# A change to a kernel

A Trainium2 kernel in raw Bass. Each change is traced through the code before it is run; then its result is given, and at the end why.

## The inputs

From the reference program:

~~~python
D_MODEL = 1024
BATCH = 1
SEQ = 1024
DEPTH = 1
DEC_BATCH = 8
DEC_SEQ = 1
PAST_LEN = 2048
PAGE_SIZE = 128
H_A = 4
HD_A = 64
G_B = 4
CHUNK_B = 128
W_B = 256
H_C = 4
HD_C = 64
DILATED_PAIRS = ((128, 1), (512, 4), (2048, 16))
WINDOW_C = 2048
N_BUCKETS = 32
MAX_DIST = 2048
POOL_WINDOWS = (2, 4, 8, 16)
G_D = 4
C_D = 64
POOL_BUF = 15
N_BRANCH = 4
MIX_W = 256
Q_BLOCK = 128
D_IN = 3 * H_A * HD_A + H_A + 2 * W_B + 3 * H_C * HD_C + G_D * C_D
N_EXPERTS = 16
N_GROUPS = 4
TOP_K = 2
D_EXPERT = 256
ALPHA = (2 * DEPTH) ** 0.25
BETA = (8 * DEPTH) ** -0.25
LN_EPS = 1e-5
NEG_INF = -1e30
kernel_name = 'hybrid_fox_gmlp_dilated_pool_moe_step'
~~~

The reference program's inputs, by name, type and shape:

~~~text
x_prompt: float32 [1, 1024, 1024]
x_sample: float32 [8, 1, 1024]
cache_k_a: float32 [1, 160, 128, 4, 64]
cache_v_a: float32 [1, 160, 128, 4, 64]
cache_logf_a: float32 [1, 160, 128, 4]
state_k_c: float32 [1, 8, 2048, 4, 64]
state_v_c: float32 [1, 8, 2048, 4, 64]
state_pool_d: float32 [1, 8, 15, 256]
page_table: int32 [8, 16]
w_in: float32 [1, 1024, 2308]
b_forget: float32 [1, 4]
sgu_ln_g: float32 [1, 256]
sgu_ln_b: float32 [1, 256]
w_spatial: float32 [1, 4, 128, 128]
b_spatial: float32 [1, 4, 128]
t5_table: float32 [32, 4]
w_pool: float32 [1, 4, 64, 64]
pool_scale: float32 [1, 256]
w_gate: float32 [1, 1024, 4096]
b_gate: float32 [1, 4, 1024]
w_branch: float32 [1, 4, 256, 1024]
w_out: float32 [1, 1024, 1024]
ln1_g: float32 [1, 1024]
ln1_b: float32 [1, 1024]
w_router: float32 [1024, 16]
b_router: float32 [16]
w1: float32 [1, 16, 1024, 256]
w3: float32 [1, 16, 1024, 256]
w2: float32 [1, 16, 256, 1024]
ln2_g: float32 [1, 1024]
ln2_b: float32 [1, 1024]
~~~

## The kernel

This version passes the check below. Parts that the changes do not touch are left out, as marked.

~~~python
import math
from contextlib import ExitStack
import numpy as np
import concourse.bass as bass
from concourse import mybir
F32 = mybir.dt.float32
F32R = mybir.dt.float32r
I32 = mybir.dt.int32
U32 = mybir.dt.uint32
ALU = mybir.AluOpType
ACT = mybir.ActivationFunctionType
AX = mybir.AxisListType
P = 128
D = 1024
KD = D // P
SEQ = 1024
NT = SEQ // P
# ... lines 18 to 22 left out
H = 4
HD = 64
W = 256
NE = 16
# ... lines 27 to 49 left out
def build(nc, a):
    ctx = ExitStack()
    with ctx:
# ... lines 53 to 66 left out
        def S(name):
            name = GOES_ON.get(name, (name, 0))[0]
            if name not in sems:
                sems[name] = ctx.enter_context(nc.semaphore(name))
            return sems[name]
        def N(name, count):
            return GOES_ON[name][1] + count
        TOKB = KD * TOK * 4
        XT, OT, MT, RING = 0, TOKB, 2 * TOKB, 3 * TOKB
# ... lines 76 to 79 left out
        BI = PD + 8192
# ... lines 81 to 91 left out
        tb = at(BI, [P, H, SEQ])
# ... lines 93 to 98 left out
        ident = at(o, [P, P]); o += 512
# ... lines 100 to 117 left out
        arec = at(o, [P, 8]); o += 32
        lgb = at(o, [P, 32]); o += 128
# ... lines 120 to 123 left out
        vo = at(o, [P, NB, W])
# ... lines 125 to 127 left out
        pA, pC = at(o, [P, NB * 17 * H + 32]), at(o + 2304, [P, NB * 4 * H + 32]); o += 2304 + 640
# ... lines 129 to 137 left out
        mx = at(o, [P, P]); o += 512
        mcol = at(o, [P, 1]); o += 32
        mrow = at(o, [P, 32]); o += 128
        dsum = at(o, [P, 32]); o += 128
        drec = at(o, [P, 32]); o += 128
        ltot = at(o, [P, 32]); o += 128
        trisA = at(o, [P, P]); o += 512
        ones = at(o, [P, P]); o += 512
# ... lines 146 to 151 left out
        pbuf = [halves + [at(OT + 2 * (TOKB // 4) + o, [P, SEQ]) for o in (0, 4096)],
# ... lines 153 to 165 left out
        ps = ctx.enter_context(nc.psum_tensor("ps", [P, 8, 512], F32))
# ... lines 167 to 170 left out
        PAIRS = [(j, hp) for j in range(NT // 2) for hp in range(H // 2)]
        UNITS = [(2 * j + a_, hp) for j, hp in PAIRS for a_ in range(2)]
        WIDE = [sum(qt >= 4 for qt, _ in UNITS[:u]) for u in range(2 * len(PAIRS) + 1)]
# ... lines 174 to 184 stand in the diff
        wH = [at(PSB, [P, WM], F32R), at(RING + TOKB, [P, WM], F32R)]
        assert BI + 4608 + 8 * (WM + 1) <= TMP and 8 * WM // 2 + 512 <= 8192
# ... lines 187 to 193 stand in the diff
        wo_hi = [at(QK, [P, KD, 512], F32R), at(XT + 16384, [P, KD, 512], F32R)]
        mL = at(MT, [P, KD, TOK], F32R)
# ... lines 196 to 225 left out
        for nm, shape, dt in (("before", [P, P], F32), ("ones2", [P, P], F32), ("valid", [P, 9], F32), ("tileno", [P, OVER], F32),
                              ("brow", [P, 16], F32), ("first", [P, 16], F32), ("base", [P, 16], F32), ("token", [P, 9], F32)):
# ... lines 228 to 257 left out
        QUEUE = list(range(8))
# ... lines 259 to 261 left out
        NQ = len(QUEUE)
        assert sorted(QUEUE) == list(range(NE + OVER))
        def emit_sp2(sp):
# ... lines 265 to 276 left out
            sp.dma_start(ln1[0][:], a["ln1_g"].to_broadcast([P, D])).then_inc(S("wo"), 16)
            sp.dma_start(ln1[1][:], a["ln1_b"].to_broadcast([P, D])).then_inc(S("wo"), 16)
            merge_weights(26, 32)
            for nm in ("before", "valid", "tileno", "first", "base", "token"):
                sp.dma_start(rt[nm][:], a[nm]).then_inc(S("rc"), 16)
            sp.dma_start(rt["brow"][:], a["b_router"].to_broadcast([P, NE])).then_inc(S("rc"), 16)
# ... lines 283 to 305 left out
            def load_w13(m, src):
                half = m % 2
                sp.dma_start(w13_raw[m % 4][:].rearrange("p k n -> p (k n)"), src[:, half * 2048:(half + 1) * 2048],
                             cond=used.get(m // 2)).then_inc(S(f"w13_{m % 4}"), 16)
            def load_w2(q, src):
                sp.dma_start(w2[q % 3][:].rearrange("p k n -> p (k n)"), src, cond=used.get(q)).then_inc(S(f"w2_{q % 3}"), 16)
            def load_rows(q):
# ... lines 313 to 318 left out
                sp.dma_start(xg[:, q % 2, :], slots_of(q), cond=used.get(q)).then_inc(S(f"xg{q % 2}"), 16)
            def store_x1(s):
# ... lines 321 to 323 left out
                sp.dma_start(a["yd"][t * P:t * P + r, :], acc[0:r, s, 0:D]).then_inc(S("xd"), 16)
# ... lines 325 to 340 left out
            sp.wait_ge(S("mask"), len(BATCHES))
# ... lines 342 to 362 left out
            sp.wait_ge(S("w13l"), N("w13l", 2 * NQ))
            sp.wait_ge(S("hid"), N("hid", 2 * NQ))
            sp.dma_start(ln2[:, 0, :], a["ln2_g"].to_broadcast([P, D])).then_inc(S("ln2"), 16)
            sp.dma_start(ln2[:, 1, :], a["ln2_b"].to_broadcast([P, D])).then_inc(S("ln2"), 16)
            for u in range(2):
                sp.wait_ge(S(f"ys{u}"), 16 * (NQ // 2))
# ... lines 369 to 383 left out
        def emit_pe2(pe, mm, tr):
# ... lines 385 to 426 left out
            def batch_of(s):
                return sum(s >= b1 for _, b1 in BATCHES)
            def x1_transposes(s):
# ... lines 430 to 435 left out
                for k in range(KD):
                    m = tr(ps[:, 4 + k // 4, (k % 4) * P:(k % 4) * P + r], acc[0:r, s, k * P:(k + 1) * P], r)
                m.then_inc(S("x1tr"), 1)
# ... lines 439 to 444 stand in the diff
                m.then_inc(S("lg"), 1)
            def positions(b):
                s0, s1 = BATCHES[b]
                pe.wait_ge(S("mask"), b + 1)
                m_ = rt["chosen"][:, s0:s1, :].rearrange("p t e -> p (t e)")
                w = NE * (s1 - s0)
                mm(ps[:, 6 + b % 2, 256:256 + w], rt["before"][:], m_, start=True, stop=True)
                mm(ps[:, 6 + b % 2, 384:384 + w], rt["ones2"][:], m_, start=True, stop=True).then_inc(S("pos"), 1)
# ... lines 453 to 456 left out
            for s in range(2, NT + 1):
# ... lines 458 to 460 left out
                logits(s - 2)
                if s == 7:
# ... lines 463 to 470 stand in the diff
            def x_transposes(q):
                u = q % 2
                pe.wait_ge(S(f"xg{u}"), 16 * (q // 2 + 1))
                for half in range(2):
                    if q >= 1:
                        pe.wait_ge(S("xl"), N("xl", 2 * (q - 1) + half + 1))
                    for k in range(4):
                        m = tr(ps[:, 4 + half, k * P:(k + 1) * P], xg[:, u, (4 * half + k) * P:(4 * half + k + 1) * P])
                    m.then_inc(S("xtr"), 1)
            def hidden(q):
# ... lines 481 to 483 left out
                for half in range(2):
                    j = (2 * q + half) % 3
                    pe.wait_ge(S("xl"), N("xl", 2 * q + half + 1))
                    pe.wait_ge(S("w13l"), N("w13l", 2 * q + half + 1))
# ... lines 488 to 521 left out
        def emit_act2(act):
# ... lines 523 to 555 left out
            def scores(b):
                s0, s1 = BATCHES[b]
                act.wait_ge(S("lg"), s1)
                act.wait_ge(S("zeroed"), 2)
                for s in range(s0, s1):
                    r = rows(WORDER[s])
                    if r < P:
                        act.activation(rt["s"][0:r, s, :], ps[0:r, 6 + b % 2, s * NE:(s + 1) * NE], ACT.Sigmoid)
                        s0 = s + 1
                act.activation(rt["s"][:, s0:s1, :].rearrange("p t e -> p (t e)"), ps[:, 6 + b % 2, s0 * NE:s1 * NE], ACT.Sigmoid
                               ).then_inc(S("score"), 1)
            for s in range(NT + 1):
# ... lines 568 to 570 left out
                act.activation(rv[:, 1:2], rv[:, 0:1], ACT.Sqrt).then_inc(S("sd"), 1)
                if s + 3 <= NT:
# ... lines 573 to 579 stand in the diff
            def w13_high(m):
                if m >= 3:
                    act.wait_ge(S("hid"), N("hid", m - 2))
                act.wait_ge(S(f"w13_{m % 4}"), 16 * (m // 4 + 1))
                act.copy(w13_hi[m % 3][:].rearrange("p k n -> p (k n)"), w13_raw[m % 4][:].rearrange("p k n -> p (k n)")
                         ).then_inc(S("w13h"), 1)
            def rows_high(q):
# ... lines 587 to 589 left out
                for half in range(2):
                    act.wait_ge(S("xtr"), N("xtr", 2 * q + half + 1))
                    act.copy(xT_hi[u][:, 4 * half:4 * half + 4, :].rearrange("p k r -> p (k r)"), ps[:, 4 + half, :]
# ... lines 593 to 610 left out
            w13_high(0)
            w13_high(1)
# ... lines 613 to 621 stand in the diff
                if q + 1 < NQ:
                    silu(q + 1)
                if q + 2 < NQ:
                    rows_high(q + 2)
                    w13_high(2 * q + 5)
                out_low(q)
                if q + 1 < NQ:
# ... lines 629 to 643 left out
        def emit_dve2(dve, link, last_norm):
# ... lines 645 to 752 left out
            def choose(b):
                s0, s1 = BATCHES[b]
                n, sl = s1 - s0, slice(s0, s1)
                dve.wait_ge(S("rc"), 112)
                dve.wait_ge(S("xs0"), CLEARED)
                dve.wait_ge(S("score"), b + 1)
                link(dve.tensor_tensor(R["sel"][:, sl], R["s"][:, sl], per_expert(R["brow"][:], n), ALU.add))
                sel4 = R["sel"][:, sl].rearrange("p t (g e) -> p (t g) e", g=4)
                cho4 = R["chosen"][:, sl].rearrange("p t (g e) -> p (t g) e", g=4)
                ranks(sel4)
                link(dve.tensor_reduce(cho4, cmp[:, 0:4 * n], AX.X, ALU.add))
                link(dve.tensor_scalar(cho4, cho4, 1.5, None, ALU.is_lt))
                link(dve.tensor_tensor(R["tmp"][:, sl], R["sel"][:, sl], R["chosen"][:, sl], ALU.mult))
                link(dve.tensor_reduce(R["gsc"][:, sl].rearrange("p t g -> p (t g)"),
                                       R["tmp"][:, sl].rearrange("p t (g e) -> p (t g) e", g=4), AX.X, ALU.add))
                ranks(R["gsc"][:, sl])
                link(dve.tensor_reduce(R["gin"][:, sl], cmp[:, 0:n], AX.X, ALU.add))
                link(dve.tensor_scalar(R["gin"][:, sl], R["gin"][:, sl], 0.5, None, ALU.is_lt))
                link(dve.tensor_tensor(R["gin"][:, sl], R["gin"][:, sl], R["valid"][:, sl].rearrange("p (t o) -> p t o", o=1)
                                       .to_broadcast([P, n, 4]), ALU.mult))
                dve.tensor_tensor(cho4, cho4, R["gin"][:, sl].rearrange("p t g -> p (t g)").rearrange("p (n o) -> p n o", o=1)
                                  .to_broadcast([P, 4 * n, 4]), ALU.mult).then_inc(S("mask"), 1)
                dve.wait_ge(S("mask"), b + 1)
                link(dve.tensor_tensor(R["tmp"][:, sl], R["chosen"][:, sl], per_expert(R["first"][:], n), ALU.mult))
                link(dve.tensor_reduce(R["top"][:, sl], R["tmp"][:, sl], AX.X, ALU.max))
                link(dve.tensor_tensor(R["oh0"][:, sl], R["tmp"][:, sl], per_token(R["top"][:, sl], n), ALU.is_equal))
                link(dve.tensor_tensor(R["oh1"][:, sl], R["chosen"][:, sl], R["oh0"][:, sl], ALU.subtract))
                link(dve.tensor_tensor(R["gate"][:, sl], R["s"][:, sl], R["chosen"][:, sl], ALU.mult))
                link(dve.tensor_reduce(R["gsum"][:, sl], R["gate"][:, sl], AX.X, ALU.add))
                link(dve.tensor_tensor(R["gate"][:, sl], R["gate"][:, sl], R["oh0"][:, sl], ALU.mult))
                link(dve.tensor_reduce(R["g0"][:, sl], R["gate"][:, sl], AX.X, ALU.add))
                link(dve.tensor_scalar(R["grec"][:, sl], R["gsum"][:, sl], 1e-30, ALPHA, ALU.max, ALU.mult))
                link(dve.reciprocal(R["grec"][:, sl], R["grec"][:, sl]))
                link(dve.tensor_tensor(R["gsum"][:, sl], R["gsum"][:, sl], R["g0"][:, sl], ALU.subtract))
                link(dve.tensor_tensor(R["g0"][:, sl], R["g0"][:, sl], R["gsum"][:, sl], ALU.subtract))
                dve.tensor_tensor(acc[:, sl, D], R["g0"][:, sl], R["grec"][:, sl], ALU.mult)
                dve.tensor_tensor(acc[:, sl, D + 1], R["gsum"][:, sl], R["grec"][:, sl], ALU.mult)
                link(dve.tensor_copy(acc[:, sl, D + 2], R["top"][:, sl]))
            def place(b):
# ... lines 792 to 795 left out
                total = ps[:, 6 + b % 2, 384:384 + NE * n].rearrange("p (t e) -> p t e", e=NE)
# ... lines 797 to 800 left out
                link(dve.tensor_tensor(R["near"][:, sl], R["rank"][:, sl], per_expert(R["base"][:], n), ALU.add))
                link(dve.scalar_tensor_tensor(R["tmp"][:, sl], R["over"][:, sl], 1e6, R["near"][:, sl], ALU.mult, ALU.add))
                pick(R["tmp"], R["slotS"], sl)
                dve.sem_inc(S("near"), 1)
# ... lines 805 to 810 left out
            def overflow():
                ne = R["pre"][:, NT + 1, :]
                link(dve.tensor_scalar(R["nt"][:], ne, P + 0.5, None, ALU.is_gt))
                for m in range(2, 9):
                    link(dve.scalar_tensor_tensor(R["nt"][:], ne, m * P + 0.5, R["nt"][:], ALU.is_gt, ALU.add))
                link(dve.tensor_copy(R["inc"][:, 0, :], R["nt"][:]))
                cur = 0
                for d in (1, 2, 4, 8):
                    dve.tensor_copy(R["inc"][:, 1 - cur, 0:d], R["inc"][:, cur, 0:d])
                    link(dve.tensor_tensor(R["inc"][:, 1 - cur, d:16], R["inc"][:, cur, d:16], R["inc"][:, cur, 0:16 - d], ALU.add))
                    cur = 1 - cur
                inc = R["inc"][:, 0, :]
                link(dve.tensor_tensor(cmp16[:], per_expert(inc, OVER), per_token(R["tileno"][:], OVER), ALU.is_le))
                link(dve.tensor_reduce(R["te"][:], cmp16[:], AX.X, ALU.add))
                link(dve.tensor_scalar(R["tei"][:, 0:OVER], R["te"][:], float(NE - 1), None, ALU.min))
                link(dve.tensor_scalar(R["tei"][:, OVER:2 * OVER], R["te"][:], NE - 0.5, None, ALU.is_lt))
                dve.tensor_scalar(R["unused"][:], R["te"][:], NE - 0.5, 1e6, ALU.is_gt, ALU.mult)
                link(dve.tensor_scalar(R["first_e"][:], R["te"][:], -1.0, float(NE), ALU.mult, ALU.add))
                dve.sem_inc(S("routed"), 1)
            def far_slots():
                inc = R["inc"][:, 0, :]
                link(dve.tensor_tensor(R["so"][:], inc, R["nt"][:], ALU.subtract))
                link(dve.tensor_scalar(R["so"][:], R["so"][:], float(P), float(NE * P - P), ALU.mult, ALU.add))
                link(dve.tensor_tensor(R["tmp"][:], R["rank"][:], per_expert(R["so"][:], NT + 1), ALU.add))
                link(dve.tensor_tensor(R["tmp"][:], R["tmp"][:], R["near"][:], ALU.subtract))
                link(dve.tensor_tensor(R["tmp"][:], R["tmp"][:], R["over"][:], ALU.mult))
                link(dve.tensor_tensor(R["near"][:], R["near"][:], R["tmp"][:], ALU.add))
                link(dve.tensor_scalar(R["tmp"][:], R["over"][:], -1e6, 1e6, ALU.mult, ALU.add))
                link(dve.tensor_tensor(R["tmp"][:], R["tmp"][:], R["near"][:], ALU.add))
                pick(R["tmp"], R["slotO"], slice(0, NT + 1))
                dve.sem_inc(S("far"), 1)
            for s in range(NT + 1):
                normed(s)
                if s + 3 <= NT:
                    merged_low(s + 3)
                if s == 5:
# ... lines 847 to 853 stand in the diff
            def w13_low(m):
                dve.wait_ge(S("w13h"), N("w13h", m + 1))
                raw, lo, hi = (w[:].rearrange("p k n -> p (k n)") for w in (w13_raw[m % 4], w13_lo[m % 3], w13_hi[m % 3]))
                dve.tensor_tensor(lo, raw, hi.bitcast(F32), ALU.subtract).then_inc(S("w13l"), 1)
            def rows_low(q):
# ... lines 859 to 863 left out
                dve.tensor_scalar(rt["to"][:, q % 8:q % 8 + 1], xg[:, u, D + 3:D + 4], 0.0 if e < NE else rt["unused"][:, e - NE:e - NE + 1],
# ... lines 865 to 867 left out
                for half in range(2):
                    dve.wait_ge(S("xh"), N("xh", 2 * q + half + 1))
                    dve.tensor_tensor(xT_lo[u][:, 4 * half:4 * half + 4, :].rearrange("p k r -> p (k r)"),
                                      ps[:, 4 + half, :],
                                      xT_hi[u][:, 4 * half:4 * half + 4, :].bitcast(F32).rearrange("p k r -> p (k r)"), ALU.subtract).then_inc(S("xl"), 1)
# ... lines 873 to 882 left out
                    dve.wait_ge(S(f"ys{u}"), 16 * (q // 2))
                dve.tensor_scalar(yo[:, u, 512:D], ps[:, 3, :], gt[:, q % 4, 1:2], None, ALU.mult).then_inc(S("yb"), 1)
# ... lines 885 to 895 stand in the diff
                if q + 1 < NQ:
                    times(q + 1)
                if q + 2 < NQ:
# ... lines 899 to 906 stand in the diff
                f = fs[0:r, s % 4]
                dve.wait_ge(S("sd"), NT + 1 + s + 2)
                link(dve.reciprocal(f[:, 4:5], f[:, 3:4]))
# ... lines 910 to 914 left out
        def emit_pool2(pool):
# ... lines 916 to 920 left out
            for b, (s0, s1) in enumerate(BATCHES):
                pool.wait_ge(S("near"), b + 1)
# ... lines 923 to 926 left out
            def add_rows(q):
                u = q % 2
                if q:
                    pool.wait_ge(S(f"ys{1 - u}"), 16 * ((q - 1) // 2 + 1))
                pool.wait_ge(S("ya"), N("ya", q + 1))
                pool.wait_ge(S("yb"), N("yb", q + 1))
                pool.indirect_dma_start(a["yd"], bass.IndirectOffsetOnAxis(rt["to"][:, q % 8:q % 8 + 1], 0), yo[:, u, :], None,
                                        bounds_check=TOK - 1, oob_is_err=False, compute_op=ALU.add).then_inc(S(f"ys{u}"), 16)
            pool.wait_ge(S("far"), 1)
# ... lines 936 to 946 stand in the diff
        def _(sp):
            sp.dma_start(ident[:], a["ident"]).then_inc(S("ident"), 16)
# ... lines 949 to 955 left out
            sp.dma_start(xT[:, :, SEQ:TOK], a["xT"][:, :, SEQ:TOK]).then_inc(S("xs"), 16)
# ... lines 957 to 964 left out
            sp.dma_start(bfb[:], a["b_forget"].to_broadcast([P, H])).then_inc(S("cst"), 16)
# ... lines 966 to 968 left out
            sp.dma_start(gbB[:, 0, :], a["sgu_ln_g"].to_broadcast([P, W])).then_inc(S("cst"), 16)
            sp.dma_start(gbB[:, 1, :], a["sgu_ln_b"].to_broadcast([P, W])).then_inc(S("cst"), 16)
# ... lines 971 to 973 left out
            sp.dma_start(swb[0:NB, 0, :], a["w_spatial_00"].to_broadcast([NB, 4])).then_inc(S("cst"), 16)
            sp.dma_start(swb[0:NB, 1, :], a["b_spatial_0"].to_broadcast([NB, 4])).then_inc(S("cst"), 16)
# ... lines 976 to 994 left out
            def self_scores(br, to):
# ... lines 996 to 999 left out
                sp.dma_start(to, there.rearrange("o (b h) -> o b h", h=H)).then_inc(S(f"selfd{br}"), 16)
# ... lines 1001 to 1012 left out
            sp.dma_start(lgb[:], a["lf_s"].rearrange("b h -> (b h)").rearrange("(o n) -> o n", o=1)
                         .to_broadcast([P, 32])).then_inc(S("lgb"), 16)
# ... lines 1015 to 1017 left out
            sp.wait_ge(S("pt_free0"), 32)
            sp.wait_ge(S("pt_free1"), 16)
# ... lines 1020 to 1025 left out
            for h in range(H):
                src = a["tb_dram"][h, P - 1:P - 1 + P * (TBW - 1)].rearrange("(p u) -> p u", u=TBW - 1)[:, 0:SEQ]
                sp.dma_start(tb[:, h, :], src).then_inc(S("tb_in"), 16)
# ... lines 1029 to 1040 left out
        def _(pe):
            mm = nc.tensor.matmul
            def tr(out, in_, n=P):
                return nc.tensor.transpose(out, in_, ident[0:n, 0:n])
# ... lines 1045 to 1091 left out
            for t in range(NT + 1):
# ... lines 1093 to 1095 left out
                for f in range(2):
                    m = tr(ps[:, 4 + t % 2, f * P:f * P + r], uv[0:r, t, f * P:(f + 1) * P], r)
                m.then_inc(S("ob_tr"), 1)
            def qk_transposes(chunk, t, base):
# ... lines 1100 to 1103 left out
                elif chunk == "qka":
                    pe.wait_ge(S("obT"), NT + 1)
                else:
                    pe.wait_ge(S("pt_free0"), 32)
                    pe.wait_ge(S("pt_free1"), 16)
                for f in range(4):
                    m = tr(ps[:, 4 + t % 2, f * P:(f + 1) * P], nat[:, t % 2, f * P:(f + 1) * P])
                m.then_inc(S(f"qk_tr_{chunk}"), 1)
            for t in TILE_ORDER[1:]:
                project("vfa", t)
            for i, t in enumerate(TILE_ORDER):
# ... lines 1115 to 1123 left out
            for h in range(H):
                for half in range(2):
# ... lines 1126 to 1132 left out
                    if n == 2:
                        mm(ps[:, 3, 0:32], ones_neg[:], lpre[:].rearrange("p t h -> p (t h)"), start=True, stop=True).then_inc(S("fb_mm"), 1)
            def attention(br, bias_ready, v_of, side, tail):
                pt_used = [32 * br, 16 * br]
                def scores(u):
                    qt, hp = UNITS[u]
                    L = P * (qt + 1)
                    if u:
                        pe.wait_ge(S("sc_free"), 32 * br + (2 * u if qt >= 4 else 2 * (u - 1)))
                    for c in range(0, L, 512):
                        e = min(L, c + 512)
                        for hh in range(2):
                            lo = 64 * hh
                            bank = 2 * hh + (c // 512 if qt >= 4 else u % 2)
                            m = mm(ps[:, bank, 0:e - c], qT[lo:lo + 64, hp, qt * P:(qt + 1) * P], kT[lo:lo + 64, hp, c:e],
                                   start=True, stop=br == 1 or e < L)
                            if br == 1 and e == L:
                                m.then_inc(S("sc"), 1)
                    if br == 0:
                        for hh in range(2):
                            bank = 2 * hh + ((L - 1) // 512 if qt >= 4 else u % 2)
                            w = (L - P) % 512
                            mm(ps[:, bank, w:w + P], ident[:], causal[:], start=False, stop=True).then_inc(S("sc"), 1)
                def transposes(u, hh):
                    qt, hp = UNITS[u]
# ... lines 1158 to 1166 stand in the diff
                    pe.wait_ge(S("rec"), 8 * br + i + 1)
                    pe.wait_ge(S("on"), 8 * br + i)
# ... lines 1169 to 1175 stand in the diff
                    if j >= 2:
                        pe.wait_ge(S("pt_free1"), 16 * br + 2 * WIDE[2 * i + 2])
                    for k in range(2 * j + 2):
                        lo = 0 if k <= 2 * j else P
                        for hh in range(2):
                            m = mm(ps[64 * hh:64 * hh + 64, 6, lo:2 * P], v_of(k, 2 * hp + hh), pT_of(br, hh)[:, k, lo:2 * P],
# ... lines 1182 to 1184 left out
                scores(0)
                for u in range(16):
                    if u < 15:
                        scores(u + 1)
# ... lines 1189 to 1194 left out
            def bias_a():
# ... lines 1196 to 1198 left out
                pe.wait_ge(S("ltot"), 1)
                mm(ps[:, 5, 0:32], trisA[:], ltot[:], start=True, stop=True).then_inc(S("lsuf"), 1)
            def tail_a():
                pe.wait_ge(S("sc_free"), 32)
# ... lines 1203 to 1218 stand in the diff
                tr(ps[:, 6, 0:P], mx[:]).then_inc(S("dmx_tr"), 1)
            def spread(br):
                pe.wait_ge(S("dmc"), br + 1)
                mm(ps[:, 6, P:P + 32], mcol[0:32, 0:1].to_broadcast([32, P]), ident[0:32, 0:32],
                   start=True, stop=True).then_inc(S("dmb"), 1)
            def total(br):
                pe.wait_ge(S("dsum"), br + 1)
                mm(ps[:, 6, 2 * P:2 * P + 32], ones[:], dsum[:], start=True, stop=True).then_inc(S("dtot"), 1)
            def values_a(s):
                b, half = s // 2, s % 2
                pe.wait_ge(S("dp"), 1)
                pe.wait_ge(S(f"vdma{s % 2}"), VD_A[s])
                if half == 0 and b >= 2:
                    pe.wait_ge(S("vo"), N("vo", b - 1))
                nr = 8 + half
                for r in range(nr):
                    a_, g = half * 8 + r, r % 4
                    w = (b * 17 + a_) * H
# ... lines 1237 to 1250 stand in the diff
                for b in range(NB):
                    for f in range(2):
                        m = mm(ps[:, bank, 384 + 2 * (NB * f + b):386 + 2 * (NB * f + b)], vo[:, b, f * P:(f + 1) * P], sel[:, 2 * f:2 * f + 2],
                               start=True, stop=True)
                m.then_inc(S("heads"), 1)
            steps = {"top_c": lambda: top(1), "spread_c": lambda: spread(1), "total_c": lambda: total(1)}
            def decode_slot(i):
                for step in SLOTS_A[i]:
                    if step in steps:
                        steps[step]()
                    else:
                        values_a(step)
            for i, t in enumerate(TILE_ORDER):
# ... lines 1264 to 1274 left out
            for g in range(4):
                if g >= 2:
                    pe.wait_ge(S("dn"), g - 1)
                col = slice(W + 64 * g, W + 64 * g + 64)
# ... lines 1279 to 1281 left out
                mm(pg[:, 0, :], bands[:, g, 0, :], vp[:, 0, col], start=True, stop=True).then_inc(S("band_mm"), 1)
            heads_out(0, 6)
            pe.wait_ge(S("dn"), 5)
            for t in range(NT + 1):
# ... lines 1286 to 1291 left out
                for f in range(2):
                    m = tr(ps[:, 4 + t % 2, f * P:f * P + r], src[:, f * P:(f + 1) * P], r)
                m.then_inc(S("d_tr"), 1)
            pe.wait_ge(S("dT"), NT + 1)
            for f in range(2):
                for c in range(3):
# ... lines 1298 to 1300 left out
                    mm(ps[:, n % 2, 0:CH], wpb[:, f, :], dT[:, f, c * CH:(c + 1) * CH],
                       start=True, stop=True).then_inc(S("po_mm"), 1)
            def bias_c():
                pe.wait_ge(S("tb_in"), 64)
# ... lines 1305 to 1314 stand in the diff
        def _(act):
            def evict(chunk, t):
# ... lines 1317 to 1375 left out
            def values_out(b):
                act.wait_ge(S("dv"), 2 * b + 2)
                act.copy(vo[:, b, :], ps[:, 2 + b % 2, 0:W]).then_inc(S("vo"), 1)
            def attention(br):
                def weights(u, hh):
                    qt, hp = UNITS[u]
                    n = 2 * u + hh
                    p_ = pbuf[br][n % 4][:, 0:P * (qt + 1)]
# ... lines 1384 to 1386 left out
                def blocks(u, hh):
                    qt, hp = UNITS[u]
                    nb = min(4, qt + 1)
                    act.wait_ge(S("pt0"), 32 * br + 2 * u + hh + 1)
# ... lines 1391 to 1397 stand in the diff
                        act.wait_ge(S("pt1"), 16 * br + 2 * WIDE[u] + hh + 1)
                        act.copy(pT_of(br, hh)[:, 4:qt + 1, P:2 * P],
                                 ps[:, 5, 0:(qt - 3) * P].rearrange("p (k r) -> p k r", r=P)).then_inc(S("pt_free1"), 1)
                weights(0, 0)
                weights(0, 1)
                for u in range(0, 16, 2):
                    weights(u + 1, 0)
                    weights(u + 1, 1)
                    blocks(u, 0)
                    blocks(u, 1)
# ... lines 1408 to 1414 stand in the diff
                        weights(u + 2, 0)
                        weights(u + 2, 1)
            def values_ready(i):
                for step in SLOTS_A[i]:
                    if step in range(1, 16, 2):
                        values_out(step // 2)
            attention(0)
            for i, t in enumerate(TILE_ORDER):
# ... lines 1423 to 1429 stand in the diff
                values_ready(9 + i)
            for n in range(6):
# ... lines 1432 to 1437 left out
            attention(1)
            emit_act2(act)
        @block.vector
        def _(dve):
            n_chain = [0]
            def link(ins):
                n_chain[0] += 1
                ins.then_inc(S("dve_chain"), 1)
                dve.wait_ge(S("dve_chain"), n_chain[0])
# ... lines 1447 to 1517 left out
            dve.tensor_tensor(ltot[:].rearrange("p (b h) -> p b h", b=NB), lfs[:, 0, :, 0, :], lfg[:, :, 0, :],
                              ALU.add).then_inc(S("ltot"), 1)
            def key_sums(s):
                b, half = s // 2, s % 2
                dve.wait_ge(S("kq"), s + 1)
                dve.tensor_reduce(sA[:, b, half * 8:half * 8 + 8, :], kq[half][:].rearrange("p r (h d) -> p r h d", h=H),
                                  AX.X, ALU.add).then_inc(S("ks"), 1)
            def key_sums_c(b):
                dve.wait_ge(S("kq"), 16 + b + 1)
                dve.tensor_reduce(sC[:, b, 0:3, :], kc[:, b % 2].rearrange("p r (h d) -> p r h d", h=H),
                                  AX.X, ALU.add).then_inc(S("ks"), 1)
# ... lines 1529 to 1559 left out
            for n in range(8):
# ... lines 1561 to 1563 left out
                dve.tensor_tensor(fb[:, n // 2, (n % 2) * 512:(n % 2) * 512 + 512].rearrange("p (t r) -> p t r", r=P),
                                  ps[:, 6 + n % 2, :].rearrange("p (t r) -> p t r", r=P),
                                  first.rearrange("p (t o) -> p t o", o=1).to_broadcast([P, 4, P]), ALU.add).then_inc(S("fb"), 1)
            def decode_out(br, bank):
                dve.wait_ge(S("heads"), N("heads", br + 1))
                for f in range(2):
                    for hh in range(2):
                        src = ps[64 * hh:64 * hh + 64, bank, 384 + 16 * f:400 + 16 * f].rearrange("p (b h) -> p b h", h=2)[:, :, hh]
                        m = dve.tensor_copy(oT[64 * hh:64 * hh + 64, 2 * br, f, SEQ:TOK], src)
                link(m)
                dve.sem_inc(S("so"), 1)
            def attention(br, bias_of, side):
                def shifted(u, hh):
                    qt, hp = UNITS[u]
                    L = P * (qt + 1)
# ... lines 1579 to 1588 left out
                    bank = 2 * hh if qt >= 4 else 2 * hh + u % 2
                    src = ps[:, bank:bank + 1 + (qt >= 4), :].rearrange("p a b -> p (a b)")[:, 0:L]
                    dve.tensor_tensor_reduce(out=pbuf[br][n % 4][:, 0:L], in0=src, in1=bias_of(2 * hp + hh, qt), scale=-1.0,
                                             scalar=3.0e38, op0=ALU.add, op1=ALU.min,
                                             accum_out=am[:, n % 8:n % 8 + 1]).then_inc(S("sc_free"), 1)
                def blocks(u, hh):
                    qt, hp = UNITS[u]
                    if qt >= 4:
                        dve.wait_ge(S("pt1"), 16 * br + 2 * WIDE[u] + hh + 1)
                        dve.wait_ge(S("pv"), 8 * br + u // 2)
                        dve.tensor_copy(pT_of(br, hh)[:, 4:qt + 1, 0:P],
                                        ps[:, 5, 0:(qt - 3) * P].rearrange("p (k r) -> p k r", r=P)).then_inc(S("pt_free1"), 1)
                def inverse_sums(i):
                    dve.wait_ge(S("ex"), 32 * br + 4 * (i + 1))
                    col = 4 * (i % 2)
                    dve.reciprocal(arec[:, col:col + 4], asum[:, col:col + 4]).then_inc(S("rec"), 1)
                def norm(i):
# ... lines 1606 to 1620 stand in the diff
                    if u and u % 2 == 0:
                        inverse_sums(u // 2 - 1)
# ... lines 1623 to 1634 left out
                inverse_sums(7)
                return lambda: norm(7)
# ... lines 1637 to 1672 stand in the diff
            attention(0, lambda h, qt: fb[:, h, 0:P * (qt + 1)], side_a)()
            link(dve.memset(sC[:, :, 3, :], 0.0))
            dve.wait_ge(S("evicted"), pj_index("qkc", NT) + 1)
# ... lines 1676 to 1678 left out
            def decode_softmax(br, s, before_total, between):
                n = s.shape[2]
                v = s[:].rearrange("p b r h -> p b h r")
                mxv = mx[:, 0:32].rearrange("p (b h) -> p b h", b=NB)
                dve.tensor_reduce(mxv, v, AX.X, ALU.max).then_inc(S("dmx"), 1)
                dve.wait_ge(S("dmx_tr"), br + 1)
                dve.tensor_reduce(mcol[0:32, :], ps[0:32, 6, 0:P], AX.X, ALU.max).then_inc(S("dmc"), 1)
                dve.wait_ge(S("dmb"), br + 1)
                link(dve.tensor_copy(mrow[:], ps[:, 6, P:P + 32]))
                mb = mrow[:].rearrange("p (b o h) -> p b o h", b=NB, o=1).to_broadcast([P, NB, n, H])
                dve.tensor_tensor(s[:], s[:], mb, ALU.subtract).then_inc(S("dsh"), 1)
                dve.wait_ge(S("dex"), br + 1)
                dve.tensor_reduce(dsum[:].rearrange("p (b h) -> p b h", b=NB), v, AX.X, ALU.add).then_inc(S("dsum"), 1)
                before_total()
                dve.wait_ge(S("dtot"), br + 1)
# ... lines 1694 to 1709 left out
            link(dve.tensor_tensor(sC[:], sC[:], bC[:].rearrange("p (o r) h -> p o r h", o=1).to_broadcast([P, NB, 4, H]), ALU.add))
            decode_softmax(1, sC, lambda: None, lambda: None)
            dve.wait_ge(S("spool"), 32)
            for g, w in enumerate(WINDOWS):
                v = spool[0:NB, 16 - w:16, 64 * g:64 * g + 64].rearrange("p w c -> p c w")
                link(dve.tensor_reduce(sd[0:NB, 64 * g:64 * g + 64], v, AX.X, ALU.add))
# ... lines 1716 to 1720 left out
                dve.tensor_copy(vp[:, :, W + 64 * g:W + 64 * g + 64],
                                ps[:, g % 2, :].rearrange("p (t c) -> p t c", t=NT)).then_inc(S("dn"), 1)
# ... lines 1723 to 1729 stand in the diff
            def gather(dst, src, index, sem):
                return pool.indirect_dma_start(dst, None, src, bass.IndirectOffsetOnAxis(index, 0)).then_inc(S(sem), 16)
# ... lines 1732 to 1734 left out
            def load_keys(s):
                b, half = s // 2, s % 2
                gather(kv[:, half, 0:8, :].rearrange("p r w -> p (r w)"), a["cache_k"], idx[:, b, half:half + 1], f"kdma{half}")
            def load_values(s):
                b, half = s // 2, s % 2
                gather(kv[:, half, 0:8, :].rearrange("p r w -> p (r w)"), a["cache_v"], idx[:, b, half:half + 1], f"vdma{half}")
                if half:
                    pool.dma_start(kv[0:1, 1, 8, :], a["s_dram"][b:b + 1, 512:512 + W]).then_inc(S("vdma1"), 16)
            def keys_c(b):
                for n, (w, d) in enumerate(DILATED):
# ... lines 1745 to 1763 left out
            for s in range(16):
                b, half = s // 2, s % 2
# ... lines 1766 to 1768 left out
                pool.wait_ge(S(f"kdma{half}"), 16 * (b + 1))
# ... lines 1770 to 1836 left out
def constants():
# ... lines 1838 to 1855 left out
    for g, w in enumerate(WINDOWS):
        near = (j <= i) & (j > i - w)
# ... lines 1858 to 1916 left out
~~~

## The check

Each version is built for the chip and then run in the instruction-level simulator with its race detector on. The run must end, and the outputs must be finite and agree with the reference within bounds. A version can fail by a data race, a semaphore race, a deadlock, NaN or inf, wrong values, a read of memory that it has not written, or a refusal by the build. The simulator fills memory that was never written with NaN and refuses most reads of bytes that still belong to an earlier tile.

## Change 1, to the kernel above

~~~diff
--- before.py
+++ after.py
@@ -174,11 +174,13 @@
         VD_A = [16 * (b + 1) * (1 + half) for b in range(NB) for half in range(2)]
         def values_c(b):
             return kv[:, b // 2 % 2, 4 * (b % 2):4 * (b % 2) + 4, :]
-        SLOTS_A = {i: [i] if i < 16 else [] for i in range(18)}
+        SLOTS_A = {i: [i - 3] if i >= 3 else [] for i in range(18)}
         for i, step in enumerate(("top_c", "spread_c", "total_c")):
-            SLOTS_A[11 + i].append(step)
+            SLOTS_A[13 + i].append(step)
+        SLOTS_A[17].append(15)
         VALUES_C = {1: (0, 1), 2: (2, 3), 4: (4, 5), 5: (6, 7)}
-        HEADS_C = 6
+        HEADS_C = 7
+        STEPS_A = {4: "top", 5: "spread", 7: "total"}
         xH, xL = at(RING, [P, KD, TOK], F32R), at(XT, [P, KD, TOK], F32R)
         oH, oL = at(QK, [P, 4, 2, TOK], F32R), at(OT, [P, 4, 2, TOK], F32R)
         wg, wL = at(BI + 4608, [P, 2, WM + 1]), at(BI + 4608, [P, 2, WM + 1], F32R)
@@ -187,7 +189,7 @@
         sg = at(BI + 256, [P, 2, CH])
         prod = at(BI + 256 + 8 * CH, [P, CH])
         WORDER = RORDER
-        BATCHES = ((0, 4), (4, 7), (7, 9))
+        BATCHES = ((0, 4), (4, 6), (6, 9))
         DX = D + 4
         wo_raw = [at(OT, [P, KD, 512]), at(XT, [P, KD, 512])]
         wo_lo = [at(OT, [P, KD, 512], F32R), at(XT, [P, KD, 512], F32R)]
@@ -439,6 +441,8 @@
             def logits(s):
                 r = rows(WORDER[s])
                 pe.wait_ge(S("x1T"), s + 1)
+                if s == BATCHES[2][0]:
+                    pe.wait_ge(S("near"), 1)
                 for k in range(KD):
                     m = mm(ps[0:r, 6 + batch_of(s) % 2, s * NE:(s + 1) * NE], x1T[:, k, 0:r], wr[:, k, :],
                            start=(k == 0), stop=(k == KD - 1))
@@ -463,8 +467,8 @@
                     pe.wait_ge(S("rc"), 112)
                     positions(0)
             x1_transposes(NT - 1)
+            positions(1)
             logits(NT - 1)
-            positions(1)
             x1_transposes(NT)
             logits(NT)
             positions(2)
@@ -573,7 +577,8 @@
                     merged_high(s + 3)
                 if s == 5:
                     scores(0)
-            scores(1)
+                if s == 7:
+                    scores(1)
             evict_x1T(NT - 1)
             evict_x1T(NT)
             scores(2)
@@ -613,9 +618,9 @@
             w13_high(2)
             rows_high(0)
             rows_high(1)
+            w13_high(3)
             silu(0)
             h_evict(0)
-            w13_high(3)
             for q in range(NQ):
                 if q + 2 < NQ:
                     w13_high(2 * q + 4)
@@ -847,7 +852,8 @@
                     choose(0)
                 if s == 6:
                     place(0)
-            choose(1)
+                if s == 7:
+                    choose(1)
             place(1)
             choose(2)
             place(2)
@@ -885,11 +891,12 @@
             w13_low(0)
             w13_low(1)
             w13_low(2)
+            overflow()
+            far_slots()
             rows_low(0)
             rows_low(1)
+            w13_low(3)
             times(0)
-            overflow()
-            w13_low(3)
             for q in range(NQ):
                 if q + 2 < NQ:
                     w13_low(2 * q + 4)
@@ -899,8 +906,6 @@
                     rows_low(q + 2)
                     w13_low(2 * q + 5)
                 out_high(q)
-                if q == 0:
-                    far_slots()
             def finish(s):
                 r = rows(WORDER[s])
                 z = acc[0:r, s, 0:D]
@@ -936,11 +941,8 @@
             for s in range(NT + 1):
                 for c in range(2):
                     scatter("slotO", s, c, SLOTS - 1, "scat_far")
-                if s == 0:
-                    pool.wait_ge(S("xd"), 16 * (NT + 1))
-                if s % 4 == 0:
-                    add_rows(s // 4)
-            for q in range(3, NQ):
+            pool.wait_ge(S("xd"), 16 * (NT + 1))
+            for q in range(NQ):
                 add_rows(q)
         block = ctx.enter_context(nc.Block())
         @block.sync
@@ -1158,9 +1160,15 @@
                     n = 2 * u + hh
                     pe.wait_ge(S("ex"), 32 * br + n + 1)
                     for c in range(1 + (qt >= 4)):
-                        pe.wait_ge(S(f"pt_free{c}"), 32 * br + n if c == 0 else 16 * br + 2 * WIDE[u] + hh)
+                        if c == 1:
+                            pe.wait_ge(S("pt_free1"), 16 * br + 2 * WIDE[u] + hh)
+                            if hh == 0 and u // 2 - 1 in ((STEPS_A, VALUES_C)[br]):
+                                pe.wait_ge(S("on"), 8 * br + u // 2)
+                        elif n:
+                            pe.wait_ge(S("pt_free0"), 32 * br + n - 1)
+                        bank = 5 if c else (4, 7)[hh]
                         for k in range(4 * c, min(qt + 1, 4 * c + 4)):
-                            m = tr(ps[:, 4 + c, (k % 4) * P:(k % 4 + 1) * P], pbuf[br][n % 4][:, k * P:(k + 1) * P])
+                            m = tr(ps[:, bank, (k % 4) * P:(k % 4 + 1) * P], pbuf[br][n % 4][:, k * P:(k + 1) * P])
                         m.then_inc(S(f"pt{c}"), 1)
                 def values(i):
                     j, hp = PAIRS[i]
@@ -1169,7 +1177,7 @@
                     for a_ in range(2):
                         for hh in range(2):
                             col = 4 * (i % 2) + 2 * a_ + hh
-                            mm(ps[64 * hh:64 * hh + 64, 7, a_ * P:(a_ + 1) * P], arec[:, col:col + 1].to_broadcast([P, 64]), ident[:],
+                            mm(ps[64 * hh:64 * hh + 64, 6, W + a_ * P:W + (a_ + 1) * P], arec[:, col:col + 1].to_broadcast([P, 64]), ident[:],
                                start=True, stop=True)
                     side(i)
                     pe.wait_ge(S("pt_free0"), 32 * br + 4 * (i + 1))
@@ -1203,16 +1211,20 @@
                 project("qkc", NT)
                 project("qkc", 0)
             def side_a(i):
-                if i == 2:
+                step = STEPS_A.get(i)
+                if step == "top":
+                    pe.wait_ge(S("pt_free1"), 2 * WIDE[2 * i + 2])
                     pe.wait_ge(S("dmx"), 1)
-                    tr(ps[:, 7, W:W + P], mx[:]).then_inc(S("dmx_tr"), 1)
-                elif i == 3:
+                    tr(ps[:, 5, 0:P], mx[:]).then_inc(S("dmx_tr"), 1)
+                elif step == "spread":
+                    pe.wait_ge(S("pt_free1"), 2 * WIDE[2 * i + 2])
                     pe.wait_ge(S("dmc"), 1)
-                    mm(ps[:, 7, W:W + 32], mcol[0:32, 0:1].to_broadcast([32, P]), ident[0:32, 0:32],
+                    mm(ps[:, 5, 0:32], mcol[0:32, 0:1].to_broadcast([32, P]), ident[0:32, 0:32],
                        start=True, stop=True).then_inc(S("dmb"), 1)
-                elif i == 5:
+                elif step == "total":
+                    pe.wait_ge(S("pt_free1"), 2 * WIDE[2 * i + 2])
                     pe.wait_ge(S("dsum"), 1)
-                    mm(ps[:, 7, W:W + 32], ones[:], dsum[:], start=True, stop=True).then_inc(S("dtot"), 1)
+                    mm(ps[:, 5, 0:32], ones[:], dsum[:], start=True, stop=True).then_inc(S("dtot"), 1)
             attention(0, bias_a, lambda k, h: va[:, k, h * 64:h * 64 + 64], side_a, tail_a)
             def top(br):
                 pe.wait_ge(S("dmx"), br + 1)
@@ -1237,14 +1249,14 @@
                     m = mm(ps[32 * g:32 * g + 32, 2 + b % 2, 0:W], pA[:, w:w + 32], kv[:, half, r, :],
                            start=(a_ < 4), stop=(a_ >= 13))
                 m.then_inc(S("dv"), 1)
-            def values_of_c(b, bank):
+            def values_of_c(b, half):
                 pe.wait_ge(S("dp"), 2)
                 pe.wait_ge(S(f"vc{b % 4}"), N(f"vc{b % 4}", 64 * (b // 4 + 1)))
                 if b >= 2:
                     pe.wait_ge(S("vo"), N("vo", NB + b - 1))
                 for r in range(4):
                     w = (b * 4 + r) * H
-                    m = mm(ps[32 * r:32 * r + 32, bank, W:2 * W], pC[:, w:w + 32], values_c(b)[:, r, :], start=True, stop=True)
+                    m = mm(ps[32 * r:32 * r + 32, 5, half * W:(half + 1) * W], pC[:, w:w + 32], values_c(b)[:, r, :], start=True, stop=True)
                 m.then_inc(S("dv"), 1)
             def heads_out(br, bank):
                 pe.wait_ge(S("vo"), N("vo", NB * (br + 1)))
@@ -1305,10 +1317,13 @@
                 pe.wait_ge(S("oDn"), 6)
                 pe.wait_ge(S("so"), 1)
             def side_c(i):
-                for n, b in enumerate(VALUES_C.get(i, ())):
-                    values_of_c(b, 7 - n)
+                if i in VALUES_C:
+                    pe.wait_ge(S("pt_free1"), 16 + 2 * WIDE[2 * i + 2])
+                for half, b in enumerate(VALUES_C.get(i, ())):
+                    values_of_c(b, half)
                 if i == HEADS_C:
-                    heads_out(1, 7)
+                    pe.wait_ge(S("pt_free1"), 32)
+                    heads_out(1, 5)
             attention(1, bias_c, lambda k, h: vp[:, k, h * 64:h * 64 + 64], side_c, lambda: None)
             emit_pe2(pe, mm, tr)
         @block.scalar
@@ -1391,7 +1406,7 @@
                     if u >= 2 and u % 2 == 0:
                         act.wait_ge(S("pv"), 8 * br + u // 2)
                     act.copy(pT_of(br, hh)[:, 0:nb, u % 2 * P:u % 2 * P + P],
-                             ps[:, 4, 0:nb * P].rearrange("p (k r) -> p k r", r=P)).then_inc(S("pt_free0"), 1)
+                             ps[:, (4, 7)[hh], 0:nb * P].rearrange("p (k r) -> p k r", r=P)).then_inc(S("pt_free0"), 1)
                 def high_blocks(u, hh):
                     qt, hp = UNITS[u]
                     if qt >= 4:
@@ -1408,7 +1423,7 @@
                     for hh in range(2):
                         blocks(u + 1, hh)
                         high_blocks(u + 1, hh)
-                    if br == 0 and u == 8:
+                    if br == 0 and u == 12:
                         act.wait_ge(S("dsh"), 1)
                         act.activation(sA[:], sA[:], ACT.Exp).then_inc(S("dex"), 1)
                     if u < 14:
@@ -1423,7 +1438,7 @@
                 evict("qkc", t)
                 values_ready(i)
             for i, t in enumerate(TILE_ORDER):
-                if i == 4:
+                if i == 6:
                     act.wait_ge(S("dsh"), 2)
                     act.activation(sC[:], sC[:], ACT.Exp).then_inc(S("dex"), 1)
                 evict("vpd", t)
@@ -1606,15 +1621,13 @@
                     j, hp = PAIRS[i]
                     dve.wait_ge(S("pv"), 8 * br + i + 1)
                     if br == 0:
-                        softmax_step(i)
+                        softmax_step(STEPS_A.get(i))
                     else:
-                        for n, b in enumerate(VALUES_C.get(i, ())):
-                            dve.tensor_copy(vo[:, b, :], ps[:, 7 - n, W:2 * W]).then_inc(S("vo"), 1)
-                        if i == HEADS_C:
-                            decode_out(1, 7)
+                        for half, b in enumerate(VALUES_C.get(i, ())):
+                            dve.tensor_copy(vo[:, b, :], ps[:, 5, half * W:(half + 1) * W]).then_inc(S("vo"), 1)
                     to = oT[:, 2 * br, hp, j * 2 * P:(j + 1) * 2 * P]
-                    link(dve.tensor_copy(to, ps[:, 7, 0:2 * P]))
-                    dve.tensor_tensor(to, ps[:, 6, 0:2 * P], to, ALU.mult).then_inc(S("on"), 1)
+                    link(dve.tensor_copy(to, ps[:, 6, W:2 * W]))
+                    dve.tensor_tensor(to, ps[:, 6, 0:W], to, ALU.mult).then_inc(S("on"), 1)
                 shifted(0, 0)
                 shifted(0, 1)
                 for u in range(16):
@@ -1637,36 +1650,38 @@
             mA = mrow[:].rearrange("p (b o h) -> p b o h", b=NB, o=1).to_broadcast([P, NB, 17, H])
             rA = drec[:].rearrange("p (b o h) -> p b o h", b=NB, o=1).to_broadcast([P, NB, 17, H])
             s16 = sA[:, :, 0:16, :]
-            def softmax_step(i):
-                if i == 2:
+            def softmax_step(step):
+                if step == "top":
                     dve.wait_ge(S("dmx_tr"), 1)
-                    dve.tensor_reduce(mcol[0:32, :], ps[0:32, 7, W:W + P], AX.X, ALU.max).then_inc(S("dmc"), 1)
-                elif i == 3:
+                    dve.tensor_reduce(mcol[0:32, :], ps[0:32, 5, 0:P], AX.X, ALU.max).then_inc(S("dmc"), 1)
+                elif step == "spread":
                     dve.wait_ge(S("dmb"), 1)
-                    link(dve.tensor_copy(mrow[:], ps[:, 7, W:W + 32]))
+                    link(dve.tensor_copy(mrow[:], ps[:, 5, 0:32]))
                     dve.tensor_tensor(sA[:], sA[:], mA, ALU.subtract).then_inc(S("dsh"), 1)
-                elif i == 5:
+                elif step == "total":
                     dve.wait_ge(S("dtot"), 1)
-                    link(dve.reciprocal(drec[:], ps[:, 7, W:W + 32]))
+                    link(dve.reciprocal(drec[:], ps[:, 5, 0:32]))
                     dve.tensor_tensor(sA[:], sA[:], rA, ALU.mult).then_inc(S("dp"), 1)
             def side_a(u):
                 if u == 0:
+                    dve.wait_ge(S("lsuf"), 1)
+                    link(dve.tensor_copy(drec[:], ps[:, 5, 0:32]))
+                elif u == 5:
                     dve.wait_ge(S("lgb"), 16)
-                    dve.wait_ge(S("lsuf"), 1)
-                    link(dve.tensor_tensor(ltot[:], ps[:, 5, 0:32], lgb[:], ALU.add))
+                    link(dve.tensor_tensor(ltot[:], drec[:], lgb[:], ALU.add))
                     link(dve.tensor_tensor(lfs[:, 0], lfs[:, 0],
                                            ltot[:].rearrange("p (b o h) -> p b o h", b=NB, o=1).to_broadcast([P, NB, 16, H]), ALU.add))
                 elif u == 1:
                     key_sums(15)
-                elif u == 2:
+                elif u == 6:
                     dve.wait_ge(S("ks"), 16)
                     link(dve.scalar_tensor_tensor(s16, s16, SCALE, lfs[:, 0], ALU.mult, ALU.add))
-                elif u == 3:
+                elif u == 7:
                     dve.wait_ge(S("selfd0"), N("selfd0", 16))
                     link(dve.tensor_scalar(sA[:, :, 16, :], sA[:, :, 16, :], SCALE, None, ALU.mult))
                     dve.tensor_reduce(mx[:, 0:32].rearrange("p (b h) -> p b h", b=NB), sA[:].rearrange("p b r h -> p b h r"),
                                       AX.X, ALU.max).then_inc(S("dmx"), 1)
-                elif u == 10:
+                elif u == 14:
                     dve.wait_ge(S("dex"), 1)
                     dve.tensor_reduce(dsum[:].rearrange("p (b h) -> p b h", b=NB), sA[:].rearrange("p b r h -> p b h r"),
                                       AX.X, ALU.add).then_inc(S("dsum"), 1)
@@ -1723,7 +1738,10 @@
             dve.sem_inc(S("dn"), 1)
             to_oT(None, "d_tr", "dT")
             decode_out(0, 6)
-            last_norm = attention(1, lambda h, qt: tb[:, h, SEQ - P - P * qt:SEQ], lambda u: None)
+            last_item = attention(1, lambda h, qt: tb[:, h, SEQ - P - P * qt:SEQ], lambda u: None)
+            def last_norm():
+                last_item()
+                decode_out(1, 5)
             emit_dve2(dve, link, last_norm)
         @block.gpsimd
         def _(pool):
~~~

### Trace

1. Hunks in order.
 - Tables: `SLOTS_A` shifts value steps by three, the C steps go to 13 to 15, and slot 17 gets step 15. `HEADS_C` becomes 7, `STEPS_A` is new.
 - `BATCHES`: (0,4),(4,6),(6,9).
 - `logits`: new wait on `near`. `positions(1)` moves before `logits(7)`. `scores(1)` and `choose(1)` move to s == 7.
 - `w13_high(3)`, `w13_low(3)`, `overflow` and `far_slots` move earlier. `add_rows` moves after all far scatters.
 - Attention: hh=1 low transposes use bank 7 and hh=0 uses bank 4. The reciprocal broadcast moves to bank 6, columns 256:512.
 - Side work (softmax steps, C values, heads) moves to bank 5.
 - ACT: the `dex` exponentials go to u == 12 and i == 6.
 - DVE: `side_a` steps are at 0, 5, 1, 6, 7, 14. `decode_out(1, 5)` runs after the last norm.

2. Low transposes. The wait is `pt_free0 >= 32*br + n - 1`, and n counts 2u+hh. Bank 4 serves even n, bank 7 odd n. For n=2 the prior user is n=0, whose copy gives count 1; the wait is 1. For n=17, the prior user is 15, count 16; the wait is 16. For n=31 it is 30. ACT reads `(4, 7)[hh]`, matching the write.

3. First trips have no or weaker waits. Does n=1 in br 0 meet the DVE read of bank 7 for `fb`? `ex >= 2` follows `shifted`, which follows the `fb` adds in the DVE queue. The skill page on PSUM states that queue is strict FIFO. In br 1, `ex >= 33` comes from ACT after all its evictions and after DVE has entered `attention(1)`. This closes.

4. Bank 6 now holds two results. The broadcasts (`start=True, stop=True`) finish before the value group starts. The Trainium skill's PSUM page says a `first_mm` clears bits, not data, over bank and quadrants. The reciprocals are complete by then, and no broadcast is issued inside the open group. The next item waits `on >= 8*br + i`, after both DVE reads. The final multiply has one PSUM input and one SBUF input, which is legal.

5. Bank 5 in branch 0. Units: u=8,9 have qt 4,5 hp 0; u=10,11 the same for hp 1; u=12..15 have qt 6,7. `side_a(4)` waits `pt_free1 >= 2*WIDE[10] = 4`, so the copies of u=8,9 are done. `side_a(5)` waits 8, `side_a(7)` waits 16. DVE reads before `on`, and `transposes(10,0)` and `(12,0)` wait `on >= 5` and `on >= 6`. i=7 has no later unit in the branch; tail and later `qk_transposes` rely on other waits. The next bank 5 writer is not fully printed, but `values_a` waits `dp >= 1`, raised after the `drec` read.

6. Can the new `on` wait close a cycle? PE at `transposes(12,0)`, c=1, needs norm(5). norm(5) needs `pv >= 6`, already issued in values(5) if that precedes unit 12. On DVE, `blocks(12,*)` waits on `pt1` of unit 12, and `shifted(14)` presumably reuses the pbufs of unit 12. If norm(5) stood after either, it would hang. Lines 1623 to 1634 are left out. The printed line puts `inverse_sums(u//2 - 1)` at even u, which suits a norm at the same u but does not prove it. This stays open.

7. ACT and DVE order for softmax A. `dmx` is raised at DVE u=7, and PE asks for it at i=4. `dsh` comes from norm(5), and ACT waits after its u=12 blocks; before, it was norm(3) and u=8, the same distance. `dex` is read at DVE u=14, formerly 10. `dsum` is needed at side(7), formerly side(5). All distances match. `drec` holds the suffix from u=0 to u=5, and "total" overwrites it at norm(7) only.

8. Bank 5 in branch 1. i=1 writes columns 0:512 for b=0,1. i=2 first waits `on >= 10`, so the DVE copies are done. u=8 comes after values(3), with `on >= 11`. i=4 and i=5 are followed by the added `on` waits of 13 and 14. i=7 waits `pt_free1 >= 32`, then writes heads at 384 and up. Data for `vo` come from norm(5), before `on` 15. `decode_out(1, 5)` reads the same columns. Does the merge wait for `so` 2 rather than `on` 16? Lines 385 to 426 and 645 to 752 are left out; this cannot be decided.

9. Slots: steps 0..14 stand in slots 3..17 and 15 joins slot 17; all sixteen appear once. s=14 waits `vo` for b=5, evicted after step 11 in slot 14. `top_c` in 13 has steps to 10 before it, one fewer than earlier. ACT exponentiates at 9+6=15, after `spread_c` in 14 and as `total_c` waits. The pool's key loads that could depend on the lost step are unprinted.

10. Routing batches. Logits 4,5 go to bank 7; 6,7,8 go to bank 6. `logits(6)` waits `near >= 1`, after `place(0)` has read bank 6. `positions(0)` is issued at PE s=7, and `logits(6)` at s=8, so no cycle. `scores(1)` needs `lg` 6, issued at PE s=7; `scores(0)` at 5 needs 4, the same offset. `positions(1)` needs mask 2 from DVE s=7. `positions(2)` follows mask 3, so scores are already read.

11. `scores` skips entries before a short tile inside a batch. The batch start moved from 7 to 6, so a short tile at position 7 would leave row 6 unwritten. `RORDER` is left out; position 0 or 4 is safe.

12. Expert stage. `w13_high(3)` waits for the first `hid`, which needs `w13l` 1 and `xl` 1; neither needs `silu(0)`. DVE issues `rows_low(0)` before `w13_low(3)`, so no cycle is formed. `overflow` holds no cross-engine wait, and neither does `far_slots`. The `xd` wait on pool now stands once, before the first add, and all scatters precede it. `to` has eight slots, and the `ys` waits keep adds within two.

13. The printed waits close every new bank. The riskiest new access is the reuse of bank 5 by high transposes after side reads, closed by `pe.wait_ge(S("on"), 8 * br + u // 2)`. What remains is a hang if the hidden DVE order puts norm late, then the unseen `so` wait and `RORDER`. A pass is the forecast.

Verdict before the run: it passes the check (chance of passing: 69 in 100).

### Result

The version failed with a data race.

~~~text
PsumBankConflict: PSUM bank conflict (core 0): PE WRITE(ps) and the earlier DVE READ(ps) both use PSUM bank 5, partitions 0-31, and nothing orders them: the earlier instruction is DVE instruction #254 and engine PE is only synchronized with DVE instructions through #253.
Prior Instruction I-8991 : DVE Reciprocal wait:S[dtot]>=1 out=[dt.float32@b56_96704_104_set:[[32, 128], [1, 32]]] in=[dt.float32@ps_set+2560:[[4096, 128], [1, 32]]]  update:S[dve_chain]++1
Current Instruction I-2783 :  PE Matmult wait:S[pt_free1]>=16 out=[dt.float32@ps_set+2560:[[4096, 128], [1, 128]]] in=[dt.float32@b17_196624_65_set:[[128, 128], [1, 128]], dt.float32@b18_197136_66_set+512:[[1024, 128], [1, 128]]] start_tensor_calc=True stop_tensor_calc=True is_transpose=True tile_size=(128, 128) tile_position=(0, 0) 
~~~

## Trying a fix

The DVE `reciprocal` that waits for `dtot` 1 reads bank 5 in the "total" step of norm(7). The PE transpose with `pt_free1` >= 16 is a qkc one: `ps[:, 4 + t % 2, ...]` puts odd tiles in bank 5. Count 16 is reached when the high blocks are copied, before values(7) and norm(7). The setting line is `mm(ps[:, 5, 0:32], ones[:], ...)`, which moved the total from bank 7; step 5 left this reuse to other waits. The repair must order the transposes after norm(7): `on` 8 follows the reciprocal in DVE order, and values(7) already stands earlier on PE. At branch 1's end `decode_out(1, 5)` likewise reads bank 5 after the final `on`; putting it before `last_item()` makes `on` 16 cover that read and its `oT` columns.

~~~diff
--- before.py
+++ after.py
@@ -1109,4 +1109,5 @@
                     pe.wait_ge(S("pt_free0"), 32)
                     pe.wait_ge(S("pt_free1"), 16)
+                    pe.wait_ge(S("on"), 8)
                 for f in range(4):
                     m = tr(ps[:, 4 + t % 2, f * P:(f + 1) * P], nat[:, t % 2, f * P:(f + 1) * P])
@@ -1741,6 +1742,6 @@
             last_item = attention(1, lambda h, qt: tb[:, h, SEQ - P - P * qt:SEQ], lambda u: None)
             def last_norm():
+                decode_out(1, 5)
                 last_item()
-                decode_out(1, 5)
             emit_dve2(dve, link, last_norm)
         @block.gpsimd
~~~

`on` reaches 8 only after norm(7) has read bank 5, so the qkc transposes follow the reciprocal. No cycle arises: norm(7) needs `dtot` and `pv` 8, both issued on PE by values(7). In branch 1 the heads need `vo` from norm(5), so taking them before norm(7) is likely free of a hang. Remaining risks are races that the first one hid: the unprinted pool waits behind the shifted slots, the merge, and the position of the short tile in `RORDER`. Chance of passing: 77 in 100.

The patched version passed the check.

The pass confirms that the first edit orders the qkc transposes after the bank 5 read; nothing was run on a chip. It gives up the overlap of those transposes with norm(7). The second edit rests on left-out lines: no message named `decode_out(1, 5)`, and no run tested that edit alone. It holds the final `on` back until the heads are copied, so it adds order not shown to be needed. The new `on` wait stands before tile 0 as well as tile 1, so it also holds back an even tile, whose bank 4 norm(7) does not touch. The try put count 16 of `pt_free1` before values(7); the printed waits put it only before the total inside values(7), and so before norm(7).

## Why change 1 failed

A PE write and a DVE read of one PSUM bank and quadrant need a semaphore between them; the message and the Trainium skill's PSUM page both rest on this. The page gives `PSUM_COLLISION` and wrong data for an overlap, and a transpose landing first would replace the sums, so a chip can be harmed. Before the change the total stood in bank 7, which `4 + t % 2` never selects.

The trace in hindsight. Step 5 went wrong. It noted that i=7 has no later unit in the branch, then closed with "`values_a` waits `dp >= 1`". It never asked whether `values_a` is issued before the next bank 5 write. The call of that writer is indeed left out, but `qk_transposes` prints its bank and both its `pt_free` waits. The side step for i=7 had already waited for `2 * WIDE[16] = 16`, so that count was spent before `dtot`.

The same diff makes `SLOTS_A` slots 0 to 2 empty, so the first `dp` wait of `values_a` now comes with slot 3. Leaning on it was weaker still.

Step 13's "The printed waits close every new bank" is false for the same reason. The `on` wait that it named, inside `transposes`, covers i=4 and i=5 but not i=7. Step 6's open question of a hang is not borne out: the patched version keeps those lines and ends.

To carry over. When a PSUM result moves to another bank, take its last reader and find the next access by another engine to that bank and quadrant, also beyond the loop. Check that this access, or an earlier instruction in its engine's queue, waits for a count raised after that read, and not only for counts already met before the result was written.
